# A change to a kernel

A Trainium2 kernel in Tile. Each change is traced through the code before it is run; then its result is given, and at the end why.

## The inputs

From the reference program:

~~~python
D_MODEL = 1024
BATCH = 1
SEQ = 512
DEPTH = 1
D_MIX = D_MODEL
D_CONV = D_MIX // 2
D_ATTN = D_MIX - D_CONV
HEAD_DIM = 64
N_HEADS = D_ATTN // HEAD_DIM
CONV_KERNEL = 31
DILATED_BRANCHES = ((128, 1), (512, 4), (2048, 16))
ROPE_THETA = 10000.0
N_EXPERTS = 32
TOP_K = 4
D_FF = D_MODEL
SWIGLU_LIMIT = 7.0
SWIGLU_ALPHA = 1.702
EXPERT_BLOCK = 128
LN_EPS = 1e-5
DEEPNORM_ALPHA = float((2 * DEPTH) ** 0.25)
DEEPNORM_BETA = float((8 * DEPTH) ** -0.25)
D_IN_PROJ = 2 * D_CONV + 3 * D_ATTN
kernel_name = "hymba_conformer_dilated_moe_deepnorm"
_drawn_inputs = setup_inputs
def setup_inputs(seed: int = 0) -> dict:
    key = jax.random.key(seed)
    ks = jax.random.split(key, 24)
    def nrm(k, shape, scale):
        return jax.random.normal(k, shape, jnp.float32) * scale
    L = DEPTH
    w_in = nrm(ks[2], (L, D_MODEL, D_IN_PROJ), D_MODEL ** -0.5)
    v_scale = jnp.concatenate([jnp.ones((D_IN_PROJ - D_ATTN,), jnp.float32),
                               jnp.full((D_ATTN,), DEEPNORM_BETA, jnp.float32)])
    w_in = w_in * v_scale
    positions = jnp.broadcast_to(jnp.arange(SEQ, dtype=jnp.int32), (BATCH, SEQ))
    return {
        "x": nrm(ks[0], (BATCH, SEQ, D_MODEL), 1.0),
        "positions": positions,
        "w_in": w_in,
        "conv_w": nrm(ks[3], (L, CONV_KERNEL, D_CONV), CONV_KERNEL ** -0.5),
        "conv_b": nrm(ks[4], (L, D_CONV), 0.02),
        "conv_ln_g": 1.0 + nrm(ks[5], (L, D_CONV), 0.02),
        "conv_ln_b": nrm(ks[6], (L, D_CONV), 0.02),
        "conv_pw_w": nrm(ks[7], (L, D_CONV, D_CONV), D_CONV ** -0.5 * DEEPNORM_BETA),
        "conv_pw_b": nrm(ks[8], (L, D_CONV), 0.02),
        "w_out": nrm(ks[9], (L, D_MIX, D_MODEL), D_MIX ** -0.5 * DEEPNORM_BETA),
        "ln1_g": 1.0 + nrm(ks[10], (L, D_MODEL), 0.02),
        "ln1_b": nrm(ks[11], (L, D_MODEL), 0.02),
        "router_w": nrm(ks[12], (L, D_MODEL, N_EXPERTS), D_MODEL ** -0.5),
        "router_b": nrm(ks[13], (L, N_EXPERTS), 0.01),
        "exp_w_gate": nrm(ks[14], (L, N_EXPERTS, D_MODEL, D_FF), D_MODEL ** -0.5),
        "exp_b_gate": nrm(ks[15], (L, N_EXPERTS, D_FF), 0.02),
        "exp_w_up": nrm(ks[16], (L, N_EXPERTS, D_MODEL, D_FF), D_MODEL ** -0.5),
        "exp_b_up": nrm(ks[17], (L, N_EXPERTS, D_FF), 0.02),
        "exp_w_down": nrm(ks[18], (L, N_EXPERTS, D_FF, D_MODEL), D_FF ** -0.5 * DEEPNORM_BETA),
        "exp_b_down": nrm(ks[19], (L, N_EXPERTS, D_MODEL), 0.02),
        "ln2_g": 1.0 + nrm(ks[20], (L, D_MODEL), 0.02),
        "ln2_b": nrm(ks[21], (L, D_MODEL), 0.02),
    }
def setup_inputs(seed=0):
    import zlib
    import numpy as np
    out = dict(_drawn_inputs(seed))
    spreads = {}
    factors = {'conv_b': 6.098,
     'conv_ln_g': 4.778,
     'conv_ln_b': 8.0,
     'conv_pw_b': 4.698,
     'router_b': 2.929,
     'exp_b_gate': 8.0,
     'exp_b_up': 8.0,
     'exp_b_down': 6.497,
     'ln2_g': 2.95,
     'ln2_b': 2.748}
    for name, (base, spread) in spreads.items():
        noise = np.random.default_rng([zlib.crc32(name.encode()), seed]).standard_normal(out[name].shape)
        drawn = base * np.exp(spread * noise) if base else spread * noise
        out[name] = __import__('jax').numpy.asarray(drawn.astype(out[name].dtype))
    for name, factor in factors.items():
        out[name] = (out[name] * factor).astype(out[name].dtype)
    return out
~~~

## The kernel

This version passes the check below. Parts that the changes do not touch are left out, as marked.

~~~python
import math
from contextlib import ExitStack
import concourse.bass as bass
import concourse.tile as tile
from concourse import mybir
from concourse.bass import ds
from concourse._compat import with_exitstack
F32 = mybir.dt.float32
F32R = mybir.dt.float32r
BF = mybir.dt.bfloat16
I32 = mybir.dt.int32
U32 = mybir.dt.uint32
AF = mybir.ActivationFunctionType
OP = mybir.AluOpType
AX = mybir.AxisListType
T, D, H, E, NE, TOPK = 512, 1024, 8, 64, 32, 4
TT, KT = T // 128, D // 128
# ... lines 18 to 23 left out
NBLK = [3] + [4] * 5 + [3] * 7 + [2] * 15 + [1] * 4
TURNS = "32222422422242223331324231433211"
def plan():
    by = {n: [p for p in range(1, NE) if NBLK[p] == n] for n in (4, 3, 2, 1)}
    seq = [0] + [by[int(n)].pop(0) for n in TURNS[1:]]
    rows, n = [], 0
    for p in seq:
        if p == seq[-1]:
            n = -(-n // 4) * 4
        rows.append((p, [((n + b) // 4, (n + b) % 4) for b in range(NBLK[p])]))
        n = max(n + NBLK[p], 4)
    return rows, -(-n // 4)
C_ID, C_MASK, C_INVF, C_SGN, C_TRI, C_IOTA1, C_IOTA32 = 0, 128, 640, 641, 672, 800, 1312
C_QOFF, C_P1, C_EID, C_KEYC, C_KEYR, C_HI, C_CAP, C_HM, CN = 1344, 1345, 1346, 1347, 1348, 1380, 1384, 1416, 1418
def shape_constants():
# ... lines 39 to 57 left out
    c[:, C_CAP:C_CAP + 32] = 32 * np.array(NBLK)
    return c
CTAIL, JORD = 4, (4, 5, 6, 7, 0, 1, 2, 3)
BANKS = (2, 2, 2, 1, 1)
RANK0 = 3.0
LASTC = NE - 4
WARM0, WARM1 = 4, (2, 2, 7)
# ... lines 65 to 72 stand in the diff
            h03=30077.5, h10=-29940.7, h11=-29916.5, h12=-28628.2, h13=29953.8, h20=-30149.1, h21=-29999.6,
            h22=-30000.2, h23=-29732.5, h30=-30005.0, h31=-30148.1, h32=-29918.2, h33=-29997.2, id=-29884.0,
            job00=-29870.9, job01=-29934.3, job10=-30162.9, job11=-30158.7, job20=-28622.0, job21=-28565.6,
            job30=-29989.7, job31=30039.4, ld2=-28535.6, lw00=-28507.2, lw01=30072.0, lw02=30170.5, lw03=30256.5,
            lw10=-28498.7, lw11=-28513.4, lw12=-28452.9, lw13=30139.5, lw20=30234.5, lw30=30160.3, lx0=-30018.4,
            lx1=-29711.4, lx2=-29878.0, lx3=-29754.7, n0=30143.2, n1=30039.4, n2=30145.1, n3=-28663.3,
# ... lines 79 to 93 left out
class Plan:
# ... lines 95 to 103 left out
    def op(self, engs, dur, fn, r=(), w=(), tab=None, after=(), bufs=(), group=None):
        i = len(self.tasks)
        deps, used = set(a for a in after if not isinstance(a, str)), set(bufs)
        late = [a for a in after if isinstance(a, str)]
        for k in list(r) + list(w):
            if isinstance(k, Buf):
                used.add(k)
# ... lines 111 to 115 left out
        for k in r:
            if k not in w:
                self.readers.setdefault(k, []).append(i)
        used = [b for b in used if b.kind is not None]
        for b in used:
            b.users.append(i)
        durs = dur if isinstance(dur, tuple) else (dur,) * len(engs)
        self.tasks.append((engs, durs, fn, deps, late, used, tab, group or self.group))
        return i
    def links(self, named):
        n = len(self.tasks)
        self.preds = [set(t[3]) for t in self.tasks]
        for i, t in enumerate(self.tasks):
            for g in t[4]:
                self.preds[i].update(named[g])
        self.succ = [[] for _ in range(n)]
        for i in range(n):
            for p in self.preds[i]:
                self.succ[p].append(i)
        self.length = [None] * n
        for i in range(n):
            stack = [i]
            while stack:
                j = stack[-1]
                todo = [s for s in self.succ[j] if self.length[s] is None]
                if todo:
                    stack += todo
                else:
                    t = self.tasks[j]
                    self.length[j] = min(t[1]) + (1.0 if "D" in t[0] else 0.2) + max(
                        (self.length[s] for s in self.succ[j]), default=0.0)
                    stack.pop()
    def order(self, lags):
        tasks, n = self.tasks, len(self.tasks)
        rank = [self.length[i] - lags.get(tasks[i][7], 0.0) for i in range(n)]
        free = dict(P=0.0, V=0.0, A=0.0, G=0.0, D=1.7)
        at = {k: {j: 0.0 for j in range(len(v))} for k, v in self.kinds.items()}
        given, held, users, busy = {}, {}, {}, {}
# ... lines 154 to 163 left out
        while early:
            cand, least = [], 1e9
            for i, es in early.items():
                engs, durs, _, _, _, used, tab, _ = tasks[i]
                t0 = 0.0
                for b in used:
                    if b not in held:
                        a = at[b.kind]
                        if b.n != given.get(b.kind, 0) or not a:
                            t0 = None
                            break
                        t0 = max(t0, min(a.values()))
                if t0 is None:
                    continue
                o = None
                for x, e in enumerate(engs):
                    st = max(t0, free[e], es[x])
                    for b in used:
# ... lines 182 to 186 left out
                    if o is None or key < o[0]:
                        o = (key, st, e, st + durs[x])
                cand.append((o[1], i, o[2], o[3]))
# ... lines 190 to 192 left out
            used, tab = tasks[i][5:7]
# ... lines 194 to 196 left out
            free[e], eng[i], end[i] = fin, e, fin + (0.8 if e == "D" else 0.0)
            for b in used:
# ... lines 199 to 209 left out
            out.append((st, end[i], i, e, {b: held[b] for b in used}))
# ... lines 211 to 216 left out
    def run(self, lags):
        for _, _, i, e, places in self.order(lags):
# ... lines 219 to 222 left out
def tile_layer(ctx: ExitStack, tc: tile.TileContext, x, positions, w_in, conv_w, conv_b, conv_ln_g,
# ... lines 224 to 227 left out
    V, S, P, G, SP = nc.vector, nc.scalar, nc.tensor, nc.gpsimd, nc.sync
# ... lines 229 to 232 left out
    px = ctx.enter_context(tc.tile_pool(name="both", bufs=2))
# ... lines 234 to 240 left out
    def piece():
        i = turn.pop(0)
        turn.append(i)
        count[0] += 1
        return ring[i].rearrange("p (k a) f -> p k (a f)", a=2)
    def expert_loads(tag, e):
        def gu_piece(c):
            def f():
                ei = e()
                t = piece().rearrange("p (g k) f -> p g k f", g=2)
                for gu, src in enumerate((exp_w_gate, exp_w_up)):
# ... lines 252 to 265 left out
    def advance(used=1):
        freed[0] += used
        while stream and count[0] - freed[0] < size[0]:
            stream.pop(0)()
    cst = per.tile([128, CN], F32, name="cst")
    acc = per.tile([128, TT, D], F32, name="acc")
    aux = per.tile([128, TT, NE, 5], BF, name="aux")
    aux0 = per.tile([128, TT, 5], BF, name="aux0")
    Gf = per.tile([128, TT, NE], F32, name="Gf")
    identb = per.tile([128, 128], BF, name="identb")
    sel = per.tile([128, 48], F32, name="sel")
    top = per.tile([128, TT, 8], F32, name="top")
    hot4 = per.tile([128, TT, 4, NE], BF, name="hot4")
    tri = per.tile([128, 128], BF, name="tri")
    onesb = per.tile([128, 128], BF, name="onesb")
# ... lines 281 to 286 left out
    perm = per.tile([128, NE], BF, name="perm")
# ... lines 288 to 290 left out
    fp = fr.enter_context(tc.tile_pool(name="front", bufs=1))
    pb = fr.enter_context(tc.tile_pool(name="banks", bufs=1, space=PSUM))
    def tiles(n, name, shape, dt=F32):
# ... lines 294 to 310 left out
    def warm(t, n):
        for _ in range(n):
            P.matmul(t.rearrange("p (a c) -> p a c", a=4), onesb, onesb[:, None, :].to_broadcast([128, 4, 128]), start=True,
                     stop=True)
    class Late:
        def __init__(self, f):
            self.f, self.v = f, None
        def __call__(self):
            if self.v is None:
                self.v = self.f()
            return self.v
    C = [fp.tile([128, T], F32, name=f"c{i}") for i in range(12)]
# ... lines 323 to 325 left out
    at = [sum(BANKS[:i]) for i in range(6)]
    bankk = ("pu", "ps", "pt", "po", "cvb")
    kinds = dict(zip(bankk, (banks[at[i]:at[i + 1]] for i in range(5))))
    kinds.update(
        dg=tiles(3 if max(PTAPS) else 1, "dg", [128, 128]), wh=[px.tile([128, KT, 128], F32R, name="wh") for _ in range(2)],
        wl=[px.tile([128, KT, 128], F32R, name="wl") for _ in range(2)], sg=tiles(2, "sg", [128, T]), psb=C[0:2], kt=C[2:3],
        qr=C[3:5] + [acc[:, 2, 0:T]], gt=[acc[:, 2, T:D], acc[:, 3, T:D]],
        vt=[a.rearrange("p (a t) -> p a t", a=TT) for a in (C[5], C[6], acc[:, 3, 0:T])], s3=C[7:9],
        s2=[a[:, 0:384] for a in C[9:11]], s0=[a[:, 384:T] for a in C[9:11]], s1=[C[11][:, 0:256], C[11][:, 256:T]],
        st=tiles(16, "st", [128, 4]), kz=kzs, lst=tiles(4, "lst", [128, 20]), zn=[Late(lambda i=i: zns()[:, i]) for i in range(2)])
    pl = Plan(kinds, bankk)
    op, buf = pl.op, pl.buf
    def dma(nbytes, dst, src, r=(), w=(), **kw):
        return op("D", max(0.45, nbytes / 359e3), lambda e: SP.dma_start(dst() if callable(dst) else dst, src), r, w, **kw)
# ... lines 340 to 343 left out
    def rk(i, c=None):
        return [("ring", i, j) for j in range(4)] if c is None else [("ring", i, c)]
    def load_win(i, c0, parts):
        for j in range(parts):
            pl.group = f"lw{i}{j}"
            n = 512 // parts
            cs = slice(j * n, (j + 1) * n)
            dma(4096 * n * 128 // 128 * 8 // 8, ring[i][:, :, cs],
                w_in[0, :, c0 + j * n:c0 + (j + 1) * n].rearrange("(k p) f -> p k f", p=128),
                w=rk(i) if parts == 1 else rk(i, j))
# ... lines 354 to 356 left out
    for tt in range(TT):
# ... lines 358 to 361 left out
    cw = buf("sg")
    dma(62000, lambda: cw.t[0:KW], conv_w[0], w=[(cw, 0)], bufs=[cw])
    for i, v in enumerate((conv_b, conv_ln_g, conv_ln_b, conv_pw_b)):
# ... lines 365 to 375 left out
    def x_trans(tt, hf):
# ... lines 377 to 384 left out
        xts.append(op("P", 0.75, f, [("acc", tt), "id"], [b]))
        copy(512, lambda: xh[ix], bv, [b], [("xh", tt, hf)])
        op("V", 0.6, lambda e: V.tensor_tensor(xl[ix], bv(), xh[ix].bitcast(F32), OP.subtract),
           [b, ("xh", tt, hf)], [("xl", tt, hf)])
    for tt in range(TT):
# ... lines 390 to 402 left out
        V.tensor_scalar(kk, kk, MAGIC, None, op0=OP.subtract)
# ... lines 404 to 408 left out
    op("V", 0.6, lambda e: V.scalar_tensor_tensor(cosT, ang, -1.0, ang, op0=OP.mult, op1=OP.max), [], ["ang"])
    op("A", 0.61, lambda e: S.activation(cosT, cosT, AF.Sin, bias=hpi[:, 0:1], scale=-1.0), [], ["ang"], tab="sin")
    op("V", 0.4, lambda e: V.tensor_scalar(sinT, sinT, cst[:, C_SGN:C_SGN + 1], None, op0=OP.mult), ["cst"], ["kk"])
# ... lines 412 to 426 left out
    last_pass, conv_last, RING = [], {}, dict(gt=0, a=1, k=2, q=3, v=0)
    def unit(n, c, pairs=False):
        pl.group = f"u_{n}{c}"
        wh, wl, b = buf("wh"), buf("wl"), buf("pu")
# ... lines 431 to 437 left out
        for n_, o, sr in cuts:
            copy(n_, (lambda o: lambda: o(wh.t))(o), (lambda sr: lambda: sr)(sr), rk(RING[n], c), [wh], after=order_u[0])
            order_u[0] = [len(pl.tasks) - 1]
            op("VG", (0.07 + n_ / 960, 0.15 + n_ / 475), (lambda o, sr: lambda e: (V if e == "V" else G).tensor_tensor(
                o(wl.t), sr, o(wh.t).bitcast(F32), OP.subtract))(o, sr), rk(RING[n], c) + [wh], [wl])
        cuts = 2 if c == 0 and n in ("gt", "a") else 1
        for h in range(cuts):
            ts, tts = slice(h * T // cuts, (h + 1) * T // cuts), range(h * TT // cuts, (h + 1) * TT // cuts)
            for pas, (w, xx, nm) in enumerate(((wh, xh, "xh"), (wl, xh, "xh"), (wh, xl, "xl"))):
# ... lines 447 to 451 left out
                last_pass.append(order_u[1][0])
        pl.group = f"r_{n}{c}"
        return b
    def conv(c):
# ... lines 456 to 484 left out
                op("V", 0.663, (lambda j: lambda e: V.scalar_tensor_tensor(
                    b.t, u[:, c, j:j + T], cT[:, c, j:j + 1], b.t, op0=OP.mult, op1=OP.add))(j), [("u", c), "cT"], [b])
        cvs.append(op("V", 0.6, lambda e: V.tensor_tensor(cv[:, c], cv[:, c], b.t, OP.add), [b], [k]))
    def glu(c):
        g, sg = unit("gt", c), buf("sg")
        op("A", 0.48, lambda e: S.activation(sg.t, g.t, AF.Tanh, scale=0.5), [g], [sg], tab="exp")
        a = unit("a", c)
        op("V", 0.6, lambda e: V.scalar_tensor_tensor(u[:, c, PADW:PADW + T], sg.t, 1.0, a.t, op0=OP.add, op1=OP.mult),
           [sg, a], [("u", c)])
# ... lines 494 to 505 left out
    def again(name, shape=(128, T), dt=F32R):
        return Late(lambda: fp.tile(list(shape), dt, name=name))
    uh = again("u", (128, 4, PADW + T))
    ah = {k: (lambda k=k: uh()[:, k, 0:T]) for k in range(4)}
    clp = [Late(lambda: px.tile([128, 2, T], F32R, name="wh")) for _ in range(2)]
# ... lines 511 to 514 left out
    wl2 = [Late(lambda i=i: wpool.tile([128, KT, 512], F32R, name=f"wt{i}")) for i in range(2)]
# ... lines 516 to 518 left out
    def pair(c):
        kb, ksw, t1, kz = unit("k", c, True), buf("sg"), buf("kt"), buf("kz")
        rope(kb, ksw)
        op("V", 0.6, lambda e: V.tensor_tensor(t1.t, kb.t, cosT, OP.mult), ["ang", kb], [t1])
# ... lines 523 to 525 left out
                V.tensor_scalar(kz.t[:, h], t1.t, cst[:, C_HM + h:C_HM + h + 1], None, op0=OP.mult) if e == "V" else
                S.activation(kz.t[:, h], t1.t, AF.Copy, scale=cst[:, C_HM + h:C_HM + h + 1])))(h), [t1, "cst"], [(kz, h)],
               bufs=[kz], after=xts)
        qb, qsw, qr = unit("q", c, True), buf("sg"), buf("qr")
        rope(qb, qsw)
        op("V", 0.6, lambda e: V.tensor_tensor(qr.t, qb.t, cosT, OP.mult), ["ang", qb], [qr], after=xts)
        sbuf_tt(lambda: qr.t, lambda: qr.t, lambda: qsw.t, OP.add, [(qsw, 4)], [qr], bufs=[qsw])
        vb, vT, vt, vp = unit("v", c), buf("sg"), buf("vt"), buf("pt")
# ... lines 534 to 540 left out
        def head(tt, h):
# ... lines 542 to 544 left out
            b, s, st, pt, pp = buf("ps"), buf(f"s{tt}"), buf("st"), buf("pt"), buf("psb")
            scores.append(op("P", max(n / 600, 0.32), lambda e: P.matmul(b.t[:, 0:n], qr.t[:, tt * 128:n], kz.t[:, h, 0:n], start=True,
                                                              stop=True), [qr, (kz, h)], [b], bufs=[kz]))
            op("V", 0.07 + n / 960, lambda e: V.tensor_tensor_reduce(
                out=s.t, in0=b.t[:, 0:n], in1=mask, scale=-0.125, scalar=3e38, op0=OP.add, op1=OP.min,
                accum_out=st.t[:, 0:1]), [b, "cst"], [s, st])
# ... lines 551 to 565 left out
            pvs.append(op("P", (0.05 if h else 0.22) * (tt + 1), pv, [pp, vt], [(po, h, tt)], bufs=[po]))
        for tt in range(TT):
# ... lines 568 to 573 left out
                op("V", 0.2, (lambda ts: lambda e: V.tensor_tensor(al[7]()[:, ts], po.t[:, ts], ah[7]()[:, ts].bitcast(F32),
                                                                   OP.subtract))(ts), r + [("ah", 7, tt)], [("al", 7, tt)],
                   bufs=[po])
# ... lines 577 to 580 left out
    def conv_tail():
# ... lines 582 to 592 left out
            op("V", 0.6, (lambda c: lambda e: V.tensor_tensor(cv[:, c], cv[:, c], pm.t, OP.subtract))(c), [pm], [("cv", c)])
# ... lines 594 to 603 left out
        for o in range(4):
# ... lines 605 to 608 left out
            pws.append(op("P", 3.41, f, rk(1) + [("u", c) for c in range(4)], [b]))
# ... lines 610 to 617 left out
    lastpv = pvs[-1]
    pl.group = "ld2"
    for tt in range(TT):
        dma(524288, acc[:, tt], x[0, tt * 128:(tt + 1) * 128, :], w=[("acc", tt)], after=pvs + cvs)
    for hf, i in ((0, 2), (1, 3)):
        dma(2097152, ring[i], w_out[0, :, hf * 512:(hf + 1) * 512].rearrange("(k p) f -> p k f", p=128), w=rk(i))
    lnps = [Late(lambda i=i: fp.tile([128, D], F32, name=f"kz{i}")) for i in range(2)]
    lnbs = Late(lambda: fp.tile([128, 2, D], F32, name="attT"))
    zns = Late(lambda: fp.tile([128, 2, D], F32, name="cv"))
    bT_ = Late(lambda: px.tile([96, 2, D], BF, name="wl"))
    bfs_ = Late(lambda: px.tile([128, 4, TT * 4 * NE], BF, name="wl"))
    asp, csp = [], []
    for k in (4, 5, 6, 0, 1, 2, 3, 7):
        pl.group = f"w{k}"
        if k < 7:
            src = cv[:, k] if k < 4 else attT[:, k - 4]
            ix = copy(512, (lambda k: lambda: ah[k]())(k), (lambda src: lambda: src)(src),
                      [("cv", k) if k < 4 else ("att", k - 4)], [("ah", k)], after=pws if k < 4 else pvs), op(
                "VG", (0.6, 1.25), (lambda k, src: lambda e: (V if e == "V" else G).tensor_tensor(
                    al[k](), src, ah[k]().bitcast(F32), OP.subtract))(k, src),
                [("ah", k), ("cv", k) if k < 4 else ("att", k - 4)], [("al", k)], after=last_pass if k < 4 else pvs)
            (csp if k < 4 else asp).extend(ix)
        for hf in range(2):
            pl.group = f"w{k}{hf}"
            w = ring[2 + hf][:, k]
            copy(512, (lambda k, hf: lambda: wh2[k, hf]())(k, hf), (lambda w: lambda: w)(w), rk(2 + hf),
                 [("wh", k, hf)], after=pvs if k > 5 and hf else last_pass)
            op("VG", (0.6, 1.25), (lambda k, hf, w: lambda e: (V if e == "V" else G).tensor_tensor(
                wl2[hf]()[:, k], w, wh2[k, hf]().bitcast(F32), OP.subtract))(k, hf, w), rk(2 + hf) + [("wh", k, hf)],
               [("wl", k, hf)], after=last_pass if hf == 0 else pws)
# ... lines 648 to 650 left out
    ndone = dict(after=last_pass)
    kinds["zt"] = [again(f"c{8 + i}", (128, 4, 128), F32) for i in range(4)]
    for i, v in enumerate((ln1_g, ln1_b)):
        dma(524288, lnps[i], bc(v, D), w=[("ln", i)], after=pvs)
# ... lines 655 to 658 left out
    for gu, src in enumerate((exp_b_gate, exp_b_up)):
# ... lines 660 to 662 left out
    gwb, pgt = buf("sg"), buf("pt")
    gw = lambda: gwb.t.rearrange("p (k a e) -> p k a e", k=KT, a=2)
    op("P", 0.05, lambda e: P.transpose(pgt.t[:, 0:16], gb.t[0:16, 0:128], ident[0:16, 0:16]), [gb, "id"], [(pgt, 0)],
       bufs=[pgt], after=[lastpv])
    op("A", 0.07, lambda e: S.activation(gbT.t[:, 0:16], pgt.t[:, 0:16], AF.Copy), [(pgt, 0)], [gbT], bufs=[pgt])
    for a in range(2):
        op("V", 0.34, (lambda a: lambda e: V.tensor_tensor(
            gw()[:, :, a], rwn, gbT.t[:, a * 8:a * 8 + 8][:, :, None].to_broadcast([128, KT, NE]), OP.mult))(a), ["ang", gbT], [(gwb, a)],
           bufs=[gwb], after=[lastpv])
    gsb = buf("sg")
# ... lines 673 to 678 left out
       bufs=[pgt])
# ... lines 680 to 689 left out
    mg = lambda: bfs_()[:, 0].rearrange("p (t a e) -> p t a e", t=TT, a=4)
    def bias_parts(gu):
# ... lines 692 to 694 left out
        op("A", 0.95, lambda e: S.activation(bT_()[:, gu], t0(), AF.Copy), r, w)
        op("VG", (1.14, 2.3), lambda e: (V if e == "V" else G).tensor_tensor(t0(), t0(), bT_()[:, gu], OP.subtract), w, r)
        for j in (1, 2):
            rr = slice(j * 32, (j + 1) * 32)
            op("A", 0.95, (lambda rr: lambda e: S.activation(bT_()[rr, gu], t0()[rr], AF.Copy))(rr), r, w)
        op("VG", (1.14, 2.3), lambda e: (V if e == "V" else G).tensor_tensor(
            t0()[64:96], t0()[64:96], bT_()[64:96, gu], OP.subtract), w, r)
        op("A", 0.95, lambda e: S.activation(bT_()[64:96, gu], t0()[64:96], AF.Copy), r, w)
    for gu in range(2):
        bias_parts(gu)
    def job(tt, hf, lst):
# ... lines 706 to 708 left out
        order = JORD
        for i, k in enumerate(order):
# ... lines 711 to 714 left out
            op("P", 0.645, f, [("wl", k, hf), ("wh", k, hf)] + ([("ah", 7, tt), ("al", 7, tt)] if k == 7 else
                                                             [("ah", k), ("al", k)]), [b])
        c = slice(hf * 512, (hf + 1) * 512)
        op("V", 0.6, lambda e: V.scalar_tensor_tensor(acc[:, tt, c], acc[:, tt, c], ALPHA, b.t, op0=OP.mult, op1=OP.add),
           [b, ("acc", tt)], [("z", tt, hf)])
# ... lines 720 to 736 left out
    lgb, lsts = buf("ps"), [buf("lst") for _ in range(TT)]
    for hf in range(2):
        for tt in range(TT):
            job(tt, hf, lsts[tt])
    for tt in range(TT):
# ... lines 742 to 751 left out
        def choose(e, lst=lst, lg=lg, tt=tt):
# ... lines 753 to 760 left out
            V.tensor_tensor(hot4[:, tt], cst[:, None, C_IOTA32:C_IOTA32 + NE].to_broadcast([128, 4, NE]),
                            f4[:, :, None].to_broadcast([128, 4, NE]), OP.is_equal)
# ... lines 763 to 780 left out
        stores.append(("x1d", tt))
# ... lines 782 to 785 left out
        for tt in range(TT):
# ... lines 787 to 790 left out
    op("V", 0.1, lambda e: V.scalar_tensor_tensor(rk0, pr0.t[:, 0:TT], 1.0, mg()[:, :, 0, 0], op0=OP.add, op1=OP.mult),
       [pr0], ["rk0"])
# ... lines 793 to 795 left out
    held = {0: [("wl", k, 0) for k in range(8)], 1: [("wl", k, 1) for k in range(8)], 4: [("wh", k, 0) for k in range(8)],
            5: [("wh", k, 1) for k in range(6)] + [(a, 7, t) for a in ("ah", "al") for t in range(TT)]}
    for n, i in enumerate(turn[0:6]):
# ... lines 799 to 802 left out
        op("D", 5.85, load, [], rk(i) + ["turn"] + held.get(i, []))
# ... lines 804 to 813 left out
    bT, bfs = bT_(), bfs_()
    MG, mrep = (bfs[:, i].rearrange("p (t a e) -> p t a e", t=TT, a=4) for i in range(2))
    MGT = bfs[:, 2].rearrange("p (t c) -> p t c", t=TT)
# ... lines 817 to 821 left out
    mw = mo.enter_context(tc.tile_pool(name="mw", bufs=2, reuse_waits="tile"))
    gd = mo.enter_context(tc.tile_pool(name="gd", bufs=4, space=PSUM, reuse_waits="tile"))
    cb = mo.enter_context(tc.tile_pool(name="cb", bufs=3, space=PSUM, reuse_waits="tile"))
    sl = mo.enter_context(tc.tile_pool(name="sl", bufs=1, space=PSUM, reuse_waits="tile"))
    iota1 = cst[:, C_IOTA1:C_IOTA1 + T]
    rows32 = mw.tile([128, 4, 128], BF, name="rows32", bufs=1)
    def hot(members, rank):
        oh = mw.tile([128, TT, 128], BF, name="oh")
        used = sum(m[2] for m in members)
        if used < 4:
            V.memset(oh[:, :, used * 32:128], 0.0)
        for p, r0, nr, b0 in members:
            for tt in range(TT):
                V.tensor_scalar(oh[:, tt, r0 * 32:(r0 + nr) * 32], iota1[:, b0 * 32:(b0 + nr) * 32], rank(p, tt), None,
                                op0=OP.is_equal)
        return oh
    def by_slot(members, oh, auxp, ps, cols):
        for p, r0, nr, b0 in members:
            for tt in range(TT):
                for r in range(r0, r0 + nr):
                    P.matmul(ps[r * 32:(r + 1) * 32, cols], oh[:, tt, r * 32:(r + 1) * 32], auxp(p, tt)[:, cols],
                             start=(tt == 0), stop=(tt == TT - 1))
    def by_row(used, ss, ps, cols):
        for r in range(used):
            P.matmul(ps[:, 8 + 5 * r + cols.start:8 + 5 * r + cols.stop], rows32[:, r], ss[:, cols], start=True, stop=True)
        return ps[:, 8:28].rearrange("p (r j) -> p r j", j=5)[:, 0:used, cols]
    def gather(st, sv):
        used, tk = st["used"], st["tk"]
        V.tensor_reduce(tk[:, 4:4 + used], sv, axis=AX.X, op=OP.add)
        V.tensor_scalar(tk[:, 4:4 + used], tk[:, 4:4 + used], 4.0, cst[:, C_QOFF:C_QOFF + 1], op0=OP.mult, op1=OP.add)
        idx = mw.tile([128, 4], I32, name="idx", bufs=3)
        V.tensor_scalar(idx[:, 0:used], tk[:, 4:4 + used], 0.0, None, op0=OP.max)
        xg = mw.tile([128, 4, 256], F32, name="xg")
        for r in range(used):
            G.indirect_dma_start(out=xg[:, r], out_offset=None, in_=x1d[:, :],
                                 in_offset=bass.IndirectOffsetOnAxis(ap=idx[:, r:r + 1], axis=0))
        st["xg"] = xg
    def slot_tiles(used):
        ss = mw.tile([128, 8], BF, name="ss")
        tk = mw.tile([128, 16], F32, name="tk", bufs=4)
        if used < 4:
            V.memset(ss, 0.0)
            V.memset(tk, 0.0)
        return ss, tk
    TOK, GATE, ALL = slice(0, 2), slice(2, 5), slice(0, 5)
    def slots(members, rank, auxp, pool=(sl, "sl")):
        oh = hot(members, rank)
        yield None
        used = sum(m[2] for m in members)
        n = used * 32
        ps = pool[0].tile([128, 512], F32, name=pool[1])
        by_slot(members, oh, auxp, ps, ALL)
        ss, tk = slot_tiles(used)
        V.tensor_copy(ss[0:n, 0:5], ps[0:n, 0:5])
        V.tensor_reduce(tk[0:n, 0:1], ps[0:n, TOK], axis=AX.X, op=OP.add)
        yield None
        st = dict(tk=tk, used=used)
        sv = by_row(used, ss, ps, ALL)
        gather(st, sv[:, :, TOK])
        V.tensor_reduce(tk[:, 8:8 + used], sv[:, :, GATE], axis=AX.X, op=OP.add)
        yield st
    def xpose(st, rows=None):
        if "xT" not in st:
            st["xT"] = mw.tile([128, 4, 8, 32], F32, name="xTg")
        n = rows or slice(0, st["used"])
        V.transpose(st["xT"][:, n].rearrange("p r b t -> p (r b t)"),
                    st["xg"][:, n].rearrange("p r (b c k) -> p (r b) k c", b=4, k=2))
# ... lines 889 to 895 stand in the diff
        V.tensor_scalar(um.rearrange("p (h k c) -> p h k c", h=2, k=4), up, LIMIT, -LIMIT, op0=OP.min, op1=OP.max)
        V.scalar_tensor_tensor(um, um, 1.0, gm, op0=OP.add, op1=OP.mult)
        V.scalar_tensor_tensor(um, um, st["tk"][:, 8 + r:9 + r], sg, op0=OP.mult, op1=OP.mult)
        V.transpose(st["hT"][:, r].rearrange("p b t -> p (b t)"), um)
    def expert(tag, rows, sel, tick, pool=(gd, "gd"), small=lambda: None, keep=False):
        ps = [pool[0].tile([128, 2, 256], F32, name=pool[1]) for _ in rows]
        bv = bT.rearrange("p g (h q j) -> p g h q j", h=2, q=4)
        for c in range(4):
            w = got[tag, "gu", c].rearrange("p g k (h q j) -> p k g h q j", h=2, q=4)
            for i, (st, r) in enumerate(rows):
                if c == 0:
                    for q in range(4):
                        P.matmul(ps[i][q * 32:(q + 1) * 32], sel[0:96], bv[:, :, :, q], start=True, stop=False)
                for k in range(2):
                    for q in range(4):
                        P.matmul(ps[i][q * 32:(q + 1) * 32], st["xT"][:, r, c * 2 + k], w[:, k, :, :, q], start=False,
# ... lines 912 to 914 left out
                if c == 3:
                    swiglu(st, r, ps[i])
# ... lines 917 to 919 left out
        while i < len(rows):
            st, r = rows[i]
            if r % 2 == 0 and i + 1 < len(rows) and rows[i + 1] [0] is st:
                units.append((st, r, 2))
                i += 2
            else:
                units.append((st, r, 1))
                i += 1
        ds_ = [pool[0].tile([128, 512], F32, name=pool[1]) for _ in units]
        for c in range(2):
            w = got[tag, "dn", c].rearrange("p k (b q c) -> p k q b c", b=4, q=4)
            for u_, (st, r, n) in enumerate(units):
                d = ds_[u_]
                for k in range(4):
                    kw = dict(start=(c == 0 and k == 0), stop=(c == 1 and k == 3))
                    for j in range(4):
                        if n == 2:
                            P.matmul(d[j * 32:(j + 1) * 32], st["hT"][:, r + j % 2, c * 4 + k],
                                     w[:, k, 2 * (j // 2):2 * (j // 2) + 2], **kw)
                        else:
                            P.matmul(d[j * 32:(j + 1) * 32, 0:256], st["hT"][:, r, c * 4 + k], w[:, k, j], **kw)
            advance()
            tick(4 + c)
        if keep:
# ... lines 944 to 951 stand in the diff
                  for j in range(1024 // w)]
            for o, a in oa:
# ... lines 954 to 972 stand in the diff
        for b, (g, r) in enumerate(rows):
            if members[g] and members[g][-1][0] == p:
                q_, r0, nr, b0 = members[g][-1]
                members[g][-1] = (p, r0, nr + 1, b0)
            else:
                members[g].append((p, r, 1, b))
    def place_expert(p):
        reg = []
        def f():
            if not reg:
                reg.append(SP.value_load(eidi[0:1, p:p + 1], min_val=0, max_val=NE - 1) if p else 0)
            return ds(reg[0], 1)
        return f
    places = {p: place_expert(p) for p, rows in order[1:]}
    for p, rows in order[1:]:
        stream += expert_loads(p, places[p])
    first_place = places[order[1][0]]
    def last_load():
# ... lines 991 to 993 left out
        for i, a in enumerate((ln2_g, ln2_b)):
            SP.dma_start(t[0:1, 2 + i], bass.AP(tensor=a.tensor, offset=a.offset, ap=[[0, 1], [1, D]]))
    stream.insert(len(stream) - 6 * (NE - 1 - LASTC) - 6, last_load)
    GS, combs = {}, []
    def begin(i):
        return [(g, s_) for g in range(len(GS), last_group(i) + 1)
                for s_ in [slots(members[g], lambda p, tt: rk1[:, tt, p:p + 1], lambda p, tt: aux[:, tt, p])]
                if next(s_, 0) is None]
    def middle(new):
        for g, s_ in new:
# ... lines 1004 to 1017 stand in the diff
        return order[min(i, NE - 1)][1][-1][0]
    assert members[0] == [(0, 0, NBLK[0], 0)]
    n0 = NBLK[0] * 32
    oh0 = hot(members[0], lambda p, tt: rk0[:, tt:tt + 1])
    ps0 = gd.tile([128, 512], F32, name="gd")
    by_slot(members[0], oh0, lambda p, tt: aux0[:, tt], ps0, TOK)
    for r in range(4):
        V.tensor_copy(rows32[:, r].rearrange("p (q t) -> p q t", q=4),
                      identb[:, None, r * 32:(r + 1) * 32].to_broadcast([128, 4, 32]))
# ... lines 1027 to 1033 stand in the diff
    selr = mw.tile([128, NE, 32], BF, name="selr", bufs=1)
    key = mw.tile([128, 3 * NE], F32, name="key", bufs=1)
    rank = mw.tile([128, 2], F32, name="rank", bufs=1)
    eidb = mw.tile([128, 1], BF, name="eidb", bufs=1)
    bd = bfs[:, 3, 0:128].rearrange("p (a e) -> p a e", a=4)
    mp = bfs[:, 3, 128:256].rearrange("p (t e) -> p t e", t=TT)
    for tt in range(TT):
# ... lines 1041 to 1043 left out
    for tt in range(TT):
        P.matmul(pc[:, 0:NE], onesb, MG[:, tt, 0], start=(tt == 0), stop=(tt == TT - 1))
    warm(wm, WARM1[0])
    for tt in range(TT):
# ... lines 1048 to 1054 left out
    V.tensor_scalar(perm, cst[:, C_IOTA32:C_IOTA32 + NE], rank[:, 1:2], None, op0=OP.is_equal)
# ... lines 1056 to 1063 left out
    g4 = mw.tile([128, D], F32, name="hT")[:, 0:T].rearrange("p (t k e) -> p t k e", t=TT, k=4)
# ... lines 1065 to 1067 left out
    V.tensor_reduce(sm, ex, axis=AX.X, op=OP.add)
# ... lines 1069 to 1074 left out
    xpose(GS[0], slice(0, 1))
    V.tensor_tensor(g4[:, :, 0], Gf, MG[:, :, 1], OP.subtract)
    V.tensor_copy(MG[:, :, 2], g4[:, :, 0])
    xpose(GS[0], slice(1, 2))
    V.tensor_tensor(MG[:, :, 3], g4[:, :, 0], MG[:, :, 2], OP.subtract)
    xpose(GS[0], slice(2, 3))
# ... lines 1081 to 1084 left out
    def setup():
        ptb = cb.tile([128, TT, 128], BF, name="cb")
        for tt in range(TT):
# ... lines 1088 to 1091 left out
        yield
        pp = cb.tile([128, TT, 4, NE], F32, name="cb")
        for tt in range(TT):
# ... lines 1095 to 1098 left out
        V.tensor_reduce(tk0[:, 8:8 + NBLK[0]], by_row(NBLK[0], ss0, ps0, GATE), axis=AX.X, op=OP.add)
        yield
        pr = cb.tile([128, TT, NE], F32, name="cb")
        for tt in range(TT):
# ... lines 1103 to 1105 left out
        V.scalar_tensor_tensor(rk1, pr, 1.0, mp, op0=OP.add, op1=OP.mult)
        b = begin(LOOK)
        yield
        middle(b)
        yield
        finish(b)
        V.tensor_copy(selr, perm[:, :, None].to_broadcast([128, NE, 32]))
        for tt in range(TT):
            S.activation(acc[:, tt], acc[:, tt], AF.Copy, scale=ALPHA)
        yield
    def add_bias():
        t = got["last"]
        GT = mw.tile([128, T], F32, name="cg")
        ps = cb.tile([128, 512], F32, name="cb")
        for tt in range(TT):
            P.transpose(ps[0:NE, tt * 128:(tt + 1) * 128], Gf[:, tt], ident)
        V.tensor_copy(GT[0:NE], ps[0:NE])
        bdp = t[0:NE, 0].rearrange("p (b q c) -> p q b c", b=4, q=4)
        yield
        for tt in range(TT):
            for hf in range(2):
                ps = cb.tile([128, 512], F32, name="cb")
                P.matmul(ps, GT[0:NE, tt * 128:(tt + 1) * 128], bdp[:, 2 * hf:2 * hf + 2], start=True, stop=True)
                c = slice(hf * 512, (hf + 1) * 512)
                V.tensor_tensor(acc[:, tt, c], acc[:, tt, c], ps, OP.add)
            yield
        for i in range(4):
            c = slice(i % 2 * 512, (i % 2 + 1) * 512)
            ps = cb.tile([128, 512], F32, name="cb")
            P.matmul(ps, one1, t[0:1, 2 + i // 2, c], start=True, stop=True)
            S.activation(t[:, i // 2, c], ps, AF.Copy)
            if i % 2:
                yield
    eps2 = mw.tile([128, 1], F32, name="eps2", bufs=1)
    V.memset(eps2, EPS)
    one1 = mw.tile([1, 128], F32, name="one1", bufs=1)
    V.memset(one1, 1.0)
    cap = cst[:, C_CAP:C_CAP + NE]
    ov = mw.tile([128, 4, NE], F32, name="ov", bufs=1)
    nit = mw.tile([1, 1], I32, name="nit", bufs=1)
    def overflow():
        pcs = cb.tile([128, 512], F32, name="cb")
        for tt in range(TT):
            P.matmul(pcs[:, 0:NE], onesb, mp[:, tt], start=(tt == 0), stop=(tt == TT - 1))
        V.tensor_tensor(ov[:, 0], pcs[:, 0:NE], cap, OP.subtract)
        V.tensor_scalar(ov[:, 1], ov[:, 0], 0.0, None, op0=OP.is_gt)
        for r in range(1, 4):
            V.scalar_tensor_tensor(ov[:, 1], ov[:, 0], 128.0 * r, ov[:, 1], op0=OP.is_gt, op1=OP.add)
        V.tensor_copy(ov[:, 2], ov[:, 1])
        for sft in (1, 2, 4, 8, 16):
            V.tensor_copy(ov[:, 3], ov[:, 2])
            V.tensor_tensor(ov[:, 2, sft:NE], ov[:, 3, sft:NE], ov[:, 3, 0:NE - sft], OP.add)
        V.tensor_tensor(ov[:, 1], ov[:, 2], ov[:, 1], OP.subtract)
        V.tensor_copy(nit, ov[0:1, 2, NE - 1:NE])
        yield
    def rounds():
        n_it = nc.values_load(nit[0:1, 0:1], min_val=0, max_val=64)
        ctr = mw.tile([128, 1], F32, name="ctr", bufs=1)
        V.memset(ctr, 0.0)
        with tc.For_i(0, n_it, 1):
            se = mw.tile([128, 4, NE], F32, name="se", bufs=1)
# ... lines 1167 to 1171 left out
            lr = mw.tile([128, 16], F32, name="lr", bufs=1)
            V.tensor_reduce(lr[:, 0:1], se[:, 1], axis=AX.X, op=OP.add)
            t3 = mw.tile([128, 5, NE], F32, name="t3", bufs=1)
            ax = mw.tile([128, TT, 5], BF, name="ax", bufs=1)
            axf = mw.tile([128, TT, 5], F32, name="axf", bufs=1)
# ... lines 1177 to 1186 left out
            sel = mw.tile([128, 32], BF, name="sel", bufs=1)
            V.tensor_copy(sel, lr[:, 1:2].to_broadcast([128, 32]))
            V.tensor_tensor(se[0:1, 3], eidf, se[0:1, 0], OP.mult)
            V.tensor_reduce(lr[0:1, 2:3], se[0:1, 3], axis=AX.X, op=OP.add)
            ei = mw.tile([1, 1], I32, name="ei", bufs=1)
            V.tensor_copy(ei, lr[0:1, 2:3])
# ... lines 1193 to 1203 stand in the diff
            last_rows()
    def stats(z):
        st = mw.tile([128, 16], F32, name="lst", bufs=4)
        for hf in range(2):
            V.bn_stats(st[:, hf * 6:hf * 6 + 6], z[:, hf * 512:(hf + 1) * 512])
        V.bn_aggr(st[:, 12:14], st[:, 0:12])
        S.activation(st[:, 14:15], st[:, 13:14], AF.Sqrt, bias=eps2)
        return st
    def outputs():
# ... lines 1213 to 1215 left out
        zn = [None] * TT
        for tt in range(TT + 1):
            if tt < TT:
                st = stats(acc[:, tt])
                V.reciprocal(st[:, 14:15], st[:, 14:15])
                V.tensor_scalar(st[:, 15:16], st[:, 12:13], st[:, 14:15], -1.0, op0=OP.mult, op1=OP.mult)
# ... lines 1222 to 1228 stand in the diff
                SP.dma_start(out[0, (tt - 1) * 128:tt * 128, :], o)
            yield
        ps = cb.tile([128, 512], F32, name="cb")
        for q in range(4):
            for tt in range(TT):
                P.matmul(ps[q * 32:(q + 1) * 32, 0:256], ohl[:, tt], acc[:, tt, q * 256:(q + 1) * 256], start=(tt == 0),
                         stop=(tt == TT - 1))
        S.activation(zl, ps[:, 0:256], AF.Copy)
# ... lines 1237 to 1239 left out
        yield
    def quarter(t, q):
        return t[q * 32:(q + 1) * 32].rearrange("p (b q c) -> p q b c", b=4, q=4)[:, q]
    def last_rows():
        V.tensor_tensor(zl, zl, dl[:, 0:256], OP.add)
        st = mw.tile([128, 16], F32, name="lst", bufs=4)
        V.bn_stats(st[:, 0:6], zl)
        ps = cb.tile([128, 512], F32, name="cb")
        for r in range(4):
            P.matmul(ps[:, r * 6:r * 6 + 6], quarters[:, r], st[:, 0:6], start=True, stop=True)
        V.bn_aggr(st[:, 12:14], ps[:, 0:24])
# ... lines 1251 to 1258 left out
    done = 0
    first = setup()
    new = []
    for i, (p, rows) in enumerate(order):
        def tick(c):
# ... lines 1264 to 1270 stand in the diff
            if c == 4:
# ... lines 1272 to 1288 stand in the diff
    ohl = mw.tile([128, TT, 32], F32, name="ohl", bufs=1)
    for tt in range(TT):
        V.tensor_scalar(ohl[:, tt], iota1[:, 0:32], rk1[:, tt, pl_:pl_ + 1], None, op0=OP.is_equal)
    tf = mw.tile([128, 2], F32, name="tf", bufs=1)
    ti = mw.tile([128, 1], I32, name="ti", bufs=1)
    V.tensor_scalar(tf[0:32, 0:1], gl["tk"][0:32, 0:1], 0.0, 2.0 * T, op0=OP.is_equal, op1=OP.mult)
    V.scalar_tensor_tensor(ti[0:32], gl["tk"][0:32, 0:1], -1.0, tf[0:32, 0:1], op0=OP.add, op1=OP.add)
# ... lines 1296 to 1298 left out
    def tick(c):
        if c == 4:
            ready_x(ngrp - 1)
        for _ in range(ENDC[c]):
            fill()
        for _ in range(ENDO[c]):
            next(outs, 0)
# ... lines 1306 to 1318 left out
def kernel(**inputs):
# ... lines 1320 to 1324 left out
    def give(name, a):
        arrays[f"in_{name}_dram"] = a
        args.append(nc.dram_tensor(f"in_{name}_dram", a.shape, mybir.dt.from_np(a.dtype), kind="ExternalInput").ap())
# ... lines 1328 to 1330 left out
    args.append(nc.dram_tensor("out_0_dram", (1, T, D), F32, kind="ExternalOutput").ap())
# ... lines 1332 to 1335 left out
~~~

## The check

Each version is built for the chip and then run in the instruction-level simulator with its race detector on. The run must end, and the outputs must be finite and agree with the reference within bounds. A version can fail by a data race, a semaphore race, a deadlock, NaN or inf, wrong values, a read of memory that it has not written, or a refusal by the build. The simulator fills memory that was never written with NaN and refuses most reads of bytes that still belong to an earlier tile. Tile gives a tile its slot at its first write; tiles of one tag take their slots in the order in which the code first writes them, while other ready work may be reordered; a deadlock over slots is found when the kernel is built.

## Change 1, to the kernel above

~~~diff
--- before.py
+++ after.py
@@ -65,8 +65,8 @@
 WARM2 = (0, 0, 0, 14, 0, 0)
 XBANKS = ("pu", "pu", "ps", "ps", "pt", "pt", "pu", "pu")
 LOOK = 2
-FILLS = (1, 1, 1, 1, 1, 1)
-ENDC, ENDO = (20, 20, 20, 20, 0, 0), (0, 3, 2, 6, 0, 0)
+FILLS = {False: (1, 1, 0, 3, 0, 1), True: (2, 2, 0, 1, 0, 1)}
+ENDC, ENDO = (99, 99, 99, 99, 0, 0), (0, 3, 2, 6, 0, 0)
 PTAPS, GTAPS = (0,) * 4, (8,) * 4
 LAGS = dict(V=1.0, bias=-28556.5, c0=30039.3, c1=30045.5, c2=-28570.8, c3=-29890.6, conv0=-29716.5, conv1=30103.6,
             conv2=-29862.2, conv3=30102.0, e0=30070.0, gw=-29862.0, h00=30081.6, h01=-29841.7, h02=-29913.8,
@@ -889,7 +889,7 @@
     def swiglu(st, r, ps):
         if "hT" not in st:
             st["hT"] = mw.tile([128, 4, 8, 32], F32, name="hT")
-        gm, um, sg = (mw.tile([128, 256], F32, name=n) for n in ("gm", "um", "sg"))
+        gm, um, sg = (mw.tile([128, 256], F32, name=n, bufs=b) for n, b in (("gm", 1), ("um", 2), ("sg", 1)))
         gate, up = (ps[:, i].rearrange("p (h c k) -> p h k c", h=2, k=4) for i in range(2))
         V.tensor_scalar(gm.rearrange("p (h k c) -> p h k c", h=2, k=4), gate, LIMIT, None, op0=OP.min)
         S.activation(sg, gm, AF.Sigmoid, scale=SALPHA)
@@ -944,8 +944,7 @@
             return ds_
         for u_, (st, r, n) in enumerate(units):
             if "yh" not in st:
-                st["yh"] = px.tile([128, D], F32R, name="wh")
-                st["yl"] = mw.tile([128, D], F32R, name="yl")
+                place_y(st)
             d = ds_[u_]
             w = 1024 // (2 if n == 2 else 4)
             oa = [((slice(r * 32, r * 32 + 32 * n), slice(j * w, (j + 1) * w)), d[j * 32 * n:(j + 1) * 32 * n, 0:w])
@@ -954,19 +953,30 @@
                 S.activation(st["yh"][o], a, AF.Copy)
             for o, a in oa:
                 V.tensor_tensor(st["yl"][o], a, st["yh"][o].bitcast(F32), OP.subtract)
-    def combine(st):
-        n = st["used"] * 32
-        cg = mw.tile([128, T], F32R, name="cg")
-        V.tensor_scalar(cg, iota1, st["tk"][:, 0:1], None, op0=OP.is_equal)
+    ys = {}
+    def place_y(st):
+        g = st["g"]
+        while any(g - 3 in c[1] for c in combs):
+            fill()
+        if g % 3 not in ys:
+            ys[g % 3] = (px.tile([128, D], F32R, name="wh") if g % 3 < 2 else
+                         bfs.rearrange("p a b -> p (a b)").bitcast(F32R))
+        st["yh"], st["yl"] = ys[g % 3], mw.tile([128, D], F32R, name="yl", bufs=3)
+    def combine(sts):
+        parts = []
+        for st in sts:
+            cg = mw.tile([128, T], F32R, name="cg")
+            V.tensor_scalar(cg, iota1, st["tk"][:, 0:1], None, op0=OP.is_equal)
+            parts += [(cg, st[y], st["used"] * 32) for y in ("yh", "yl")]
         yield
         for tt in range(TT):
             for hf in range(2):
                 c = slice(hf * 512, (hf + 1) * 512)
                 ps = cb.tile([128, 512], F32, name="cb")
-                P.matmul(ps, cg[0:n, tt * 128:(tt + 1) * 128], st["yh"][0:n, c], start=True, stop=False)
-                P.matmul(ps, cg[0:n, tt * 128:(tt + 1) * 128], st["yl"][0:n, c], start=False, stop=True)
+                for j, (cg, y, n) in enumerate(parts):
+                    P.matmul(ps, cg[0:n, tt * 128:(tt + 1) * 128], y[0:n, c], start=(j == 0), stop=(j == len(parts) - 1))
                 V.tensor_tensor(acc[:, tt, c], acc[:, tt, c], ps, OP.add)
-            yield
+                yield
     order, ngrp = plan()
     members = [[] for _ in range(ngrp)]
     for p, rows in order:
@@ -1004,14 +1014,14 @@
             next(s_)
     def finish(new):
         for g, s_ in new:
-            GS[g] = next(s_)
+            GS[g] = dict(next(s_), g=g)
     def ready_x(n):
         for g in range(n + 1):
             if "xT" not in GS[g]:
                 xpose(GS[g])
     def fill():
         while combs:
-            if next(combs[0], 0) is None:
+            if next(combs[0][0], 0) is None:
                 return
             combs.pop(0)
     def last_group(i):
@@ -1027,7 +1037,7 @@
     ss0, tk0 = slot_tiles(NBLK[0])
     V.tensor_copy(ss0[0:n0, TOK], ps0[0:n0, TOK])
     V.tensor_reduce(tk0[0:n0, 0:1], ps0[0:n0, TOK], axis=AX.X, op=OP.add)
-    GS[0] = dict(tk=tk0, used=NBLK[0])
+    GS[0] = dict(tk=tk0, used=NBLK[0], g=0)
     gather(GS[0], by_row(NBLK[0], ss0, ps0, TOK))
     sel0 = mw.tile([128, 32], BF, name="sel0", bufs=1)
     V.tensor_scalar(sel0, cst[:, C_EID:C_EID + 1].to_broadcast([128, 32]), 0.0, None, op0=OP.is_equal)
@@ -1193,11 +1203,12 @@
             V.tensor_scalar(ctr, ctr, 1.0, None, op0=OP.add)
             reg = SP.value_load(ei[0:1, 0:1], min_val=0, max_val=NE - 1)
             st = list(slots([(0, 0, 4, 0)], lambda p, tt: lr[:, 4 + tt:5 + tt], lambda p, tt: ax[:, tt], (cb, "cb")))[2]
+            st["g"] = 0
             xpose(st)
             stream[:] = expert_loads("loop", lambda: ds(reg, 1))
             advance(0)
             expert("loop", [(st, r) for r in range(4)], sel, lambda c: None)
-            for _ in combine(st):
+            for _ in combine([st]):
                 pass
             for _ in outputs():
                 pass
@@ -1222,7 +1233,7 @@
                 zn[tt] = mw.tile([128, D], F32, name="xg")
                 S.activation(zn[tt], acc[:, tt], AF.Identity, bias=st[:, 15:16], scale=st[:, 14:15])
             if tt:
-                o = mw.tile([128, D], F32, name=("yl", "yl", "xTg", "hT")[tt - 1])
+                o = mw.tile([128, D], F32, name=("yl", "yl", "xTg", "hT")[tt - 1], bufs=3 if tt < 3 else 2)
                 V.tensor_tensor(o.rearrange("p (b q c) -> p q b c", b=4, q=4),
                                 zn[tt - 1].rearrange("p (q b c) -> p q b c", q=4, b=4), gv, OP.mult)
                 G.tensor_tensor(o, o, b2, OP.add)
@@ -1264,7 +1275,7 @@
             if c == 0:
                 middle(new)
             if c == 0 and i == 1:
-                combs.append(overflow())
+                combs.append((overflow(), ()))
             if c == 1:
                 finish(new)
                 new.clear()
@@ -1272,17 +1283,21 @@
                 ready_x(last_group(i + 1))
             if c == 5:
                 new.extend(begin(i + 1 + LOOK))
-            for _ in range(FILLS[c]):
+            for _ in range(FILLS[len(rows) > 2][c]):
                 fill()
         if i + 1 < NE:
             expert(p, [(GS[g], r) for g, r in rows], selr[:, p] if p else sel0, tick, small=lambda: next(first, 0))
         else:
             break
         if i == LASTC:
-            combs.append(add_bias())
-        while done < ngrp - 1 and order[i + 1][1][0][0] > done:
-            combs.append(combine(GS[done]))
-            done += 1
+            combs.append((add_bias(), ()))
+        ready = order[i + 1][1][0][0] if i + 1 < NE - 1 else ngrp - 1
+        while done < ready:
+            n = 2 if done < ngrp - 3 else 1
+            if done + n > ready:
+                break
+            combs.append((combine([GS[g] for g in range(done, done + n)]), range(done, done + n)))
+            done += n
     gl = GS[ngrp - 1]
     pl_, rl = order[-1]
     assert rl == [(ngrp - 1, 0)] and members[-1] == [(pl_, 0, 1, 0)]
~~~

### Trace

1. Diff in order.
- `FILLS` becomes a dict of two 6-tuples; four `ENDC` entries go from 20 to 99.
- `gm`, `um`, `sg` get bufs 1, 2, 1.
- The per-group `yh`/`yl` tiles move to `place_y`: `yh` rotates over `ys[0]`, `ys[1]` (px tag `wh`) and `ys[2]`, a view of `bfs`; `yl` gets three slots.
- `combine` takes a list of groups and accumulates up to four matmuls in one `cb` bank, yielding after each half.
- `finish`, `GS[0]` and `rounds` add key `g`.
- `fill` and `combs` use (generator, groups) pairs.
- `outputs` gives `yl` bufs 3, the others 2.
- The scheduler tail pairs groups.

2. Layout from `plan()`. The running n after turns 0, 1, ... is 4, 6, 8, 10, 12, 16, 18, 20, 24, 26, 28, 30, 34, 36, 38, 40, 43, 46, 49, 50, 53, 55, 59, 61, 64, 65, 69, 72, 75, 77, 78. The last expert is rounded up to block 80, so it is (20, 0) and `ngrp` = 21. Group 0 has 3 rows used, group 19 has 2 (blocks 76, 77), group 20 has 1, and the rest 4.

3. Pairing. At i=0 and 1, `ready` = 1 and a pair does not fit. At i=2, `ready` = 2 and (0,1) is queued. At i=5, (2,3) is queued; at i=8, (4,5). At i=12 `ready` = 8 and (6,7) is queued. At i=28 `ready` = 18, so (16,17) is queued by then; `n` becomes 1 at done=18. At i=29 `ready` = 19 and 18 is queued. At i=30 the else branch gives 20 and 19 is queued. Groups 0 to 19 are each combined once.

4. Could `place_y(g)` overwrite a y whose combine is not queued yet, which `any(g - 3 in c[1] ...)` would not notice?
- g=3 first appears at i=5 and needs 0, queued at i=2. g=4 at i=6 needs 1, same pair. g=5 at i=8 needs 2, queued at i=5.
- Straddling: i=12 holds blocks 30 to 33, groups 7 and 8. g=8 needs 5, queued at i=8.
- i=17 (43 to 45) opens g=11 and needs 8; at i=16 `ready` = 10, so (8,9) is queued.
- i=20 (50 to 52) opens g=13 and needs 10; at i=19 `ready` = 12, so (10,11) is queued.
- i=23 opens g=15 and needs 12; at i=22 `ready` = 14. i=26 opens g=17 and needs 14; at i=25 `ready` = 16.
- i=29 opens g=19 and needs 16; (16,17) is queued at i=28.

Group 20 is the kept one and is not placed by this loop. Every needed combine is queued, and the while loop issues it fully before the new write is traced.

5. Does that while loop end? `fill` steps `combs[0][0]`; a generator that is exhausted gives 0 and is popped, then the next starts. Each comb is finite, and `c[1]` is either `()` or a range, so `in` is legal. `place_y` runs in `expert`, not inside a comb, so no generator re-enters itself. It holds `gd` tiles, while combs take `cb` banks. No circle appears.

6. `ys[2]`: `bfs` is `[128, 4, 512]` BF, 4096 bytes, so the f32r view has 1024 columns, which matches D. Who still reads `bfs`? MG, mrep, MGT and `bd` serve routing and `setup`; `mp` sits at `bfs[:, 3, 128:256]` and is read by `rk1` in `setup` and by `overflow`. The first write to `ys[2]` is g=2, at i=3. `overflow` is queued at i=1, c=0, and `FILLS[False][0]` = 1 steps it in that same tick through its only yield, so its `mp` reads are traced earlier. The f32r writes overlap the same tile, so Tile orders them behind those reads. Does `rounds` read `mp` or MG? Lines 1167 to 1171 and 1177 to 1186 are left out; the printed parts use `lr`, `ax`, `se` and `eidf`. Where `rk1` is stored is also left out. No printed late read touches `bfs`.

7. Operands of that view: the ScalarE copy writes f32r, VectorE reads it bitcast to F32, and TensorE reads it as the moving operand, all in SBUF. The start is a tile start, so 4-byte alignment holds. Whether `bitcast` accepts a change of element size is builder behaviour that the printed code does not exercise; the size divides evenly.

8. `ys[0]` and `ys[1]` take the two `wh` slots for good. Does a later px `wh` allocation follow? None is printed after the front; `outputs` takes `xg`, `yl`, `xTg`, `hT`. Lines 1213 to 1215 are left out. In the loop, `st["g"] = 0` reuses `ys[0]`, already placed, and -3 is in no range.

9. `yl`: slot of g reuses g-3, whose readers are issued by step 4. In `outputs`, tt=1 and 2 pass bufs=3 for `yl`; tt=3 and 4 pass 2 for `xTg` and `hT`, equal to the pool default. Tag counts agree. `gm` and `sg` with one slot: next `gm` write waits for the `um` multiply, and next `sg` for the gate multiply, both earlier in VectorE order. This costs time only.

10. `combine`: two `cg` tiles fill both `cg` slots; the following comb begins only after the previous is exhausted, so its `cg` writes wait on issued matmuls. `add_bias` takes one `cg` under the same FIFO. Accumulation: j=0 starts, the last j stops, with 4 matmuls of K 96, 96, 128, 128 for (0,1). All write the same full `[128, 512]` bank, so only the first clears bits; the Trainium skill's PSUM page says the following ones then add. Each `y[0:n]` covers rows written by its experts: group 0 reads 96, group 19 reads 64. No unwritten bytes enter.

11. Are all combs drained before `stats(acc)`? Pairs give 9 × 9 = 81 steps, singles 2 × 9, `add_bias` 7, `overflow` 1: 107 in total, with about 6 fills per expert over 30 turns. Even the backlog at the end is far below the 99 fills at c=0 of the last expert, and `outs` begins at c=1. Sums in `acc` are complete.

12. `add_bias` enters at i=28; `last_load` is inserted before the loads of the last four turns, so `got["last"]` is set before expert 28 can finish. `GS` entries get `g` in both `finish` and group 0, and `rounds` sets it, so no missing key.

13. Space: `yl` adds 4096 bytes, `gm` and `sg` drop 1024 each, net +2048 bytes per partition. The total cannot be formed, since tiles are left out.

14. Weighing: slot rotation, pairing, accumulation and draining all close. The riskiest new access is the write of group 2's y over `bfs`, closed by the fill after `combs.append((overflow(), ()))` at i=1. Remaining doubt is the 2 KiB growth, the widening bitcast and unprinted late readers of `bfs`. The forecast is a pass.

Verdict before the run: it passes the check (chance of passing: 75 in 100).

### Result

The version deadlocked.

~~~text
DeadlockException: Deadlock detected!
Tile tk_5923 (needed by I-5925, InstTensorReduce from kernel.py::876) is waiting for a slot of tag 'tk' (without tag= or offset=, a tile's tag is its name) of pool 'mw' (bufs=4); all of that tag's slots are held by tk_4597, tk_4995, tk_5484, tk_5704.
If the tiles on a line above must be live at the same time, raise bufs= for their tag or give some of them another tag.
  line 1347, in kernel: with tile.TileContext(nc) as tc:
~~~

## Trying a fix

The build stops at tk_5923: I-5925 waits while four `tk` tiles hold all four slots. A group's `tk` is first written in `middle(new)` at c=0 and last read by the `cg` compare in `combine`. Counting from `plan()`, groups 8 to 12 get theirs at i=10, 12, 14, 15 and 16, matching the number gaps. The change's pairing queues (8,9) only after expert 15, and at i=16 `middle(new)` precedes the fill. So groups 8 to 11 hold the slots while 12 asks. Groups 12 to 16 repeat this at i=23, since (12,13) is queued after i=22. Elsewhere the peak is four. The repair must supply five live slots. A fifth slot costs 64 bytes per partition before padding and keeps pairing and trace order.

~~~diff
--- before.py
+++ after.py
@@ -859,5 +859,5 @@
     def slot_tiles(used):
         ss = mw.tile([128, 8], BF, name="ss")
-        tk = mw.tile([128, 16], F32, name="tk", bufs=4)
+        tk = mw.tile([128, 16], F32, name="tk", bufs=5)
         if used < 4:
             V.memset(ss, 0.0)
~~~

Five slots cover both peaks, at i=16 and i=23; each following fill writes both `cg` tiles and releases two `tk` slots. The other rotating tags do not wait on a combine, and the `yl` waits close because every pair is queued before its slot is wanted. Risks that remain are the total SBUF space with the larger `yl`, the widening `bitcast` of `bfs`, and left-out late readers of it. A pass is the likelier result. Chance of passing: 80 in 100.

The patched version was refused by the build.

~~~text
DOES NOT COMPILE: [INTERNAL_ERROR] [NCC_INLA001] Unhandled exception with message: === BIR verification failed ===
Reason: Instruction output is consumed by FP32r matmult I-3672 but is not rounded to FP32r
Instruction: I-1879
Opcode: TensorReduce
Instruction Source: (TensorReduce: I-1879)Source Kernel "kernel:"File "kernel.py",line 764
Output index: 0
Argument AP:
Access Pattern: [[2048,128],[1,32]]
Offset: 0
Memory Location: {wl_1878}@SB<0,154016>(128x4096)#Internal DebugInfo: <wl_1878||[128, 4, 512]>
[cut]
~~~

### A second try, on top of the first

The run shows the slot fault gone: the build now reaches verification and meets a second fault of the change that the deadlock hid. FP32r matmul I-3672 reads `wl_1878`, the [128, 4, 512] tile `bfs`, while I-1879, a TensorReduce at line 764, writes 32 elements there unrounded; the message is cut afterwards. `place_y` set this off by making `ys[2]` an F32R bitcast of `bfs`, which `combine` multiplies from. Old routing writes and new y writes thereby share one memory location, so ordering cannot help. One repair is a tile whose writers all round. `ys[0]` and `ys[1]` already are such tiles. A new `px` tile of tag `wl` takes the slot of `bfs` after its last use, likely without extra space; `bT` keeps the other.

~~~diff
--- before.py
+++ after.py
@@ -960,6 +960,5 @@
             fill()
         if g % 3 not in ys:
-            ys[g % 3] = (px.tile([128, D], F32R, name="wh") if g % 3 < 2 else
-                         bfs.rearrange("p a b -> p (a b)").bitcast(F32R))
+            ys[g % 3] = px.tile([128, D], F32R, name="wh" if g % 3 < 2 else "wl")
         st["yh"], st["yl"] = ys[g % 3], mw.tile([128, D], F32R, name="yl", bufs=3)
     def combine(sts):
~~~

The new tile has only F32R writers: the ScalarE copies into `yh`. Tags such as `yl` and `cg` already serve F32 and F32R through separate tiles in the passing kernel. Group 2 first writes at i=3, after `overflow` has read `mp`, so the slot can be released. A left-out later use of `bfs`, such as `rk1` stored inside it or a read in `rounds`, would bring a new slot deadlock. That is the main doubt, and a pass stays likelier. Chance of passing: 77 in 100.

The patched version passed the check.

The run confirms both mends together on the check; it was not run on a chip. The patch cures both faults, keeps pairing and gives up one `tk` slot's space. "must supply five live slots" is too strong: starting the waiting combine before `middle(new)` would also free a slot. "other rotating tags do not wait on a combine" is false: `cg` waits on its matmuls too. The five-slot patch was never passed alone.

## Why change 1 failed

A tile keeps its slot until its last use has finished, so a delayed reader lengthens the life of every tile whose last use it is, `tk` included. Before the change, `combine` was queued for one group at a time: group 8 after i=13, its `cg` written at i=14, before group 12 asked at i=16. Waiting for group 9 moved that read behind `middle(new)`.

The second fault has another rule: the build refused a VectorE write that is not rounded to FP32r, in a tile that an FP32r matmul reads. The write named in the message is not a y write, so the check evidently goes by the memory location: earlier use for other data counts, however well ordered. Before the change, `yh` was an F32R tile of its own, and `bfs` fed no matmul through an F32R view.

On a chip. The build stops while the instructions are being ordered, so no program exists and nothing reaches a chip.

The trace in hindsight. No step visited `tk = mw.tile([128, 16], F32, name="tk", bufs=4)`. Step 9 counted slots for `yl`, `gm`, `sg` and the `outputs` tags, and step 10 for `cg`. Both left out `tk`, which `combine` also reads, and step 14 then claimed that slot rotation closes.

Step 4 came close: it noted that `(8,9)` is queued by i=16, and the layout of step 2 puts that after i=15. It tested this only against the `yh` rotation, not against `new.extend(begin(i + 1 + LOOK))`, which decides when the next `tk` is written. Step 5's "No circle appears" looked only at `gd` and `cb` tiles and at generator nesting.

For the second fault, step 6 listed the routing uses of `bfs` but asked only about order. Step 7 checked the new writer, the readers and the alignment of the view, not whether the earlier writers of the same tile round to F32R. Its doubt, a `bitcast` that changes element size, was not the fault: the refusal named rounding.

Step 4 dates one pair a turn late: `ready` is already 18 at i=27, so `(16,17)` is queued then and not at i=28. Its conclusion for g=19 stands.

The block layout of step 2, the pairing of step 3 and the 107 steps of step 11 recount correctly.

To carry over. When a change delays or pairs the last reader of a rotating tile, list every tag that this reader touches, unchanged ones included. Count the live tiles at each new first write, in code order, against `bufs`. When it reuses a tile under an F32R view, check the dtype of the tile's earlier writers as well as their order.
